# A change to a kernel

A Trainium2 kernel in Tile for eight cores. Each change is traced through the code before it is run; then its result is given, and at the end why.

## The inputs

From the reference program:

~~~python
D_MODEL = 1024
BATCH = 1
SEQ = 1024
DEPTH = 2
CHUNK = 64
N_META = 16
HEAD_DIM = 64
N_GROUPS = 4
GROUP_W = D_MODEL // N_GROUPS
MIX_W = N_GROUPS * GROUP_W
CONV_K = 3
SWA_HEADS = GROUP_W // HEAD_DIM
SWA_KV_HEADS = SWA_HEADS // 2
SWA_GQA = SWA_HEADS // SWA_KV_HEADS
SWA_WINDOW = 128
SWA_WIN_CHUNKS = SWA_WINDOW // CHUNK
ROPE_THETA = 500000.0
ROPE_DIMS = HEAD_DIM // 4
RET_HEADS = GROUP_W // HEAD_DIM
RET_THETA = 10000.0
RET_EPS = 1e-6
RWKV_HEADS = GROUP_W // HEAD_DIM
DECAY_LORA = 32
A_LORA = 32
V_LORA = 32
G_LORA = 64
RWKV_GN_EPS = 64e-5
D_FF = 256 * round(8 * D_MODEL / 3 / 256)
LN_EPS = 1e-5
ALPHA = (2 * DEPTH) ** 0.25
BETA = (8 * DEPTH) ** -0.25
CONV_P = 3 * GROUP_W
SWA_P = SWA_HEADS * HEAD_DIM + 2 * SWA_KV_HEADS * HEAD_DIM
RET_P = 4 * GROUP_W
RWKV_SIZES = (GROUP_W, GROUP_W, GROUP_W, DECAY_LORA, A_LORA, G_LORA)
RWKV_P = sum(RWKV_SIZES)
IN_SIZES = (CONV_P, SWA_P, RET_P, RWKV_P)
IN_P = sum(IN_SIZES)
~~~

The reference program's inputs, by name, type and shape, before any split over the cores:

~~~text
x: bfloat16 [1, 1024, 1024]
meta_tokens: bfloat16 [16, 1024]
ln_in_g: bfloat16 [1024]
ln_in_b: bfloat16 [1024]
w_in: bfloat16 [2, 1024, 3200]
conv_w: bfloat16 [2, 3, 256]
swa_sinks: bfloat16 [2, 4]
rwkv_mu: bfloat16 [2, 896]
rwkv_w0: bfloat16 [2, 256]
rwkv_w_up: bfloat16 [2, 32, 256]
rwkv_a0: bfloat16 [2, 256]
rwkv_a_up: bfloat16 [2, 32, 256]
rwkv_g_up: bfloat16 [2, 64, 256]
rwkv_k_k: bfloat16 [2, 256]
rwkv_k_a: bfloat16 [2, 256]
rwkv_r_k: bfloat16 [2, 4, 64]
rwkv_gn_w: bfloat16 [2, 256]
rwkv_gn_b: bfloat16 [2, 256]
rwkv_v0: bfloat16 [1, 256]
rwkv_v_down: bfloat16 [1, 256, 32]
rwkv_v_up: bfloat16 [1, 32, 256]
w_out: bfloat16 [2, 1024, 1024]
ln1_g: bfloat16 [2, 1024]
ln1_b: bfloat16 [2, 1024]
ffn_w_up: bfloat16 [2, 1024, 5632]
ffn_conv_w: bfloat16 [2, 3, 5632]
ffn_w_down: bfloat16 [2, 2816, 1024]
ln2_g: bfloat16 [2, 1024]
ln2_b: bfloat16 [2, 1024]
~~~

## The kernel

This version passes the check below. Parts that the changes do not touch are left out, as marked.

~~~python
import ml_dtypes
import numpy as np
import concourse.bass as bass
from concourse import mybir
BF = mybir.dt.bfloat16
F32 = mybir.dt.float32
AF = mybir.ActivationFunctionType
OP = mybir.AluOpType
AX = mybir.AxisListType
DBG = None
NT = 144
PF = 16
ALPHA = 4.0 ** 0.25
GROUPS = [list(range(8))]
LEVELS = (4, 8, 16, 32, 64)
NEG = -1e30
RING = 10
DECAY = -float(np.exp(-0.5)) * 0.5
def input_shard_spec():
    return {}
def _gammas():
    return 1.0 - 2.0 ** (-5.0 - np.arange(4, dtype=np.float64))
def _pack(parts):
    off, cols = {}, []
    pos = 0
    for name, a in parts:
        a = np.asarray(a, np.float32).reshape(128, -1)
        off[name] = (pos, a.shape[1])
        pos += a.shape[1]
        cols.append(a)
    return off, np.concatenate(cols, axis=1)
# ... lines 32 to 116 left out
        mask = np.full((128, 256), NEG)
# ... lines 118 to 124 left out
        rc = np.zeros((128, 2, 9))
# ... lines 126 to 136 left out
        soff, sm = _pack([("m0", m0), ("m1", 1.0 - m0), ("rc", rc), ("bm", bm),
                          ("eps", np.full((128, 1), 1e-5)), ("epsr", np.full((128, 1), 1e-6)),
                          ("epsg", np.full((128, 1), 64e-5)),
                          ("kb", np.full((128, 1), 0.5 * np.log(65536.0) + np.log(0.5)))])
        smalls.append(sm)
    return off, np.stack(tabs), soff, np.stack(smalls)
def kernel(tc, ins, outs):
    nc = tc.nc
    V, S, G, T = nc.vector, nc.scalar, nc.gpsimd, nc.tensor
    out = outs[0]
    coff, ctab = _const_table()
    toff, ttab, soff, stab = _core_tables()
# ... lines 149 to 155 left out
    prev_v = nc.vector.snap((pid_v + 7) % 8)
    def dep(inst, on):
        tc.add_manual_dep(inst.ins, on.ins.name, mybir.DependencyInfo(mybir.DependencyClass.Sync, mybir.DependencyReason.DATA), reason="hold")
    def after(inst, *deps):
        for d in deps:
            if d is not None:
                tc.add_manual_dep(inst.ins, d.ins.name, mybir.DependencyInfo(mybir.DependencyClass.NoSync, mybir.DependencyReason.DATA), reason="table order")
        return inst
    from contextlib import ExitStack
    with ExitStack() as es:
        cp = es.enter_context(tc.sbuf_pool(name="const", bufs=1))
        wp = es.enter_context(tc.sbuf_pool(name="wts", bufs=1))
        ap = es.enter_context(tc.sbuf_pool(name="act", bufs=1))
        pp = es.enter_context(tc.psum_pool(name="pp", bufs=1))
        NB = {"bk": 3, "bs": 2, "acc": 3}
        def bank(dt=F32, tag="bk"):
            if dt == F32:
                return pp.tile([128, 512], F32, name=tag, tag=tag, bufs=NB[tag])
            return pp.tile([128, 1024], BF, name=tag + "b", tag=tag, bufs=NB[tag])
        def abank():
            return bank(F32, "acc")[:, 0:3 * NT].rearrange("p (a t) -> p a t", t=NT)
        ALIAS = {}
# ... lines 178 to 198 left out
        def at(name, shape, dt=BF, bufs=1):
            tag, bufs = ALIAS.get(name, (name, bufs))
            return ap.tile(shape, dt, name=name, tag=tag, bufs=bufs)
        def dump(name, t):
            if DBG is not None:
                DBG(nc, name, t)
        le0 = S.preload_act_table_set("natural_log_exp_and_others")
        xa_ = wp.tile([128, 4096], BF, name="wring", tag="wring", bufs=RING)
# ... lines 207 to 209 left out
        sm = cp.tile([128, stab.shape[2]], F32, name="sm")
        cbi = cp.tile([128, 128], BF, name="cbi")
        cb = cp.tile([128, ctab.shape[1] - 128], BF, name="cb")
        tb = cp.tile([128, ttab.shape[2]], BF, name="tb")
        lor = cp.tile([128, 2, 6, 128], BF, name="lor")
        vdn = cp.tile([128, 2, 32], BF, name="vdn")
        vup = cp.tile([32, 256], BF, name="vup")
        G.memset(lor[:], 0.0)
        ident = cbi[:]
        S.dma_start(out=cbi[:], in_=ctab_d[:, 0:128])
        nc.sync.dma_start(out=sm[:], in_=stab_d[bass.ds(pid_s, 1), :, :].rearrange("a p f -> p (a f)"))
        nc.sync.dma_start(out=xm[16:32, :], in_=ins["x"][0, bass.ds(prev_s * 128 + 112, 16), :])
        def C(name):
            o, n = coff[name]
            return ident if name == "ident" else cb[:, o - 128:o - 128 + n]
        def SM(name, k=0):
            o, n = soff[name]
            return sm[:, o + k:o + k + 1]
        def TB(name):
            o, n = toff[name]
            return tb[:, o:o + n]
# ... lines 231 to 241 left out
        def load_params(nm_, rows, eng):
# ... lines 243 to 251 left out
            pc = cp.tile([128, n], F32, name=f"prm{nm_}")
# ... lines 253 to 256 left out
        S.dma_start(out=xm[0:16, :], in_=ins["meta_tokens"][:, :])
        prm["A"] = load_params("A", rowsA, [nc.sync, S])
        def PR(l, nm, k=0, n=1):
            t, base, per = pinfo[nm]
            o = base + per * l + k
            return prm[t][:, o:o + n]
        wdma = []
        def wload(out_, in_):
            d = nc.sync.dma_start(out=out_, in_=in_)
            if len(wdma) >= 2:
                dep(d, wdma[-2])
            wdma.append(d)
        def chunk():
            return wp.tile([128, 4096], BF, name="wring", tag="wring", bufs=RING)
        class Cols:
            def __init__(self, src, lo, n, eng):
                self.parts = []
                for c0 in range(0, n, 512):
                    cw = min(512, n - c0)
                    v = chunk()[:, 0:8 * cw].rearrange("p (k n) -> p k n", k=8)
                    wload(v, src[:, :, lo + c0:lo + c0 + cw])
                    self.parts.append(v)
            def __call__(self, k, m):
                return self.parts[m // 4][:, k, 128 * (m % 4):128 * (m % 4) + 128]
        wts = []
# ... lines 282 to 312 left out
        sel = cp.tile([32, 16], BF, name="sel")
# ... lines 314 to 316 left out
        for src, n, c0 in ((xt, 128, PF), (xm, 32, 0)):
# ... lines 318 to 338 left out
            for k in range(8):
                if n == 128:
                    o_, i_ = hb[:, k, c0:c0 + n], pt[:, 128 * k:128 * k + n]
                else:
                    o_, i_ = hb[:, k, 0:16], ptf[:, 16 * k:16 * k + 16]
                if k % 2 == 0:
                    V.tensor_scalar(o_, i_, PR(0, "lni_g", k), PR(0, "lni_b", k), OP.mult, OP.add)
                else:
                    S.activation(o_, i_, AF.Identity, bias=PR(0, "lni_b", k), scale=PR(0, "lni_g", k))
        tset["th"] = after(S.preload_act_table_set("exp_and_others"), last)
        dump("hb0", hb)
        drv = []
        for l in range(2):
            d = cp.tile([128, 20], F32, name=f"drv{l}")
# ... lines 353 to 358 left out
        scan1 = cp.tile([128, 2, NT], F32, name="scan1")
# ... lines 360 to 363 left out
        for s in LEVELS:
            for p in range(2):
                Xz[s, p] = cp.tile([128, 2, 128], BF, name=f"Xz{s}{p}")
                G.memset(Xz[s, p][:], 0.0)
        gbd = cp.tile([128, 8, 2, 128], BF, name="gbd")
        G.memset(gbd[:], 0.0)
        sbd = cp.tile([128, 2, 2, 128], BF, name="sbd")
        G.memset(sbd[:], 0.0)
        vB = cp.tile([128, 128], BF, name="vB")
        G.memset(vB[:], 0.0)
        ka = cp.tile([128, 2, 256], BF, name="ka")
        G.memset(ka[:], 0.0)
        xs1 = cp.tile([128, 464], BF, name="xs1")
        G.memset(xs1[:], 0.0)
        u_ = cp.tile([128, 2, NT + 2], F32, name="cu")
        G.memset(u_[:], 0.0)
        prm["B"] = load_params("B", rowsB, [G])
        fr = at("frow", [66, 4, 128])
        G.dma_start(out=fr[:], in_=ins["ffn_conv_w"].rearrange("l k (r f) -> (l k r) f", f=128).rearrange("(a b) f -> b a f", a=4))
        fcw = cp.tile([128, 264], F32, name="fcw")
        pt = bank(BF, "bs")
        for q in range(4):
            T.transpose(pt[:, 66 * q:66 * q + 66], fr[:, q, :], ident[0:66, 0:66])
        V.tensor_copy(fcw[:], pt[:, 0:264])
        G.dma_start(out=vdn[:], in_=ins["rwkv_v_down"][0].rearrange("(j p) r -> p j r", p=128))
        G.dma_start(out=vup[:], in_=ins["rwkv_v_up"][0])
        V.tensor_scalar(drv[1][:, 15:17], PR(0, "v0", 0, 2), 0.5, None, OP.mult)
        snk = cp.tile([128, 8], F32, name="snk")
        snb = at("snb", [128, 8])
        G.dma_start(out=snb[:], in_=ins["swa_sinks"][:, :].flatten().partition_broadcast(128))
        V.tensor_copy(snk[:], snb[:])
        def inproj(w, tiles, hb, tag="bk", cuts=((0, NT),)):
            b = bank(F32, tag)
            bv = b[:, 0:3 * NT].rearrange("p (a t) -> p a t", t=NT)
            for c0, c1 in cuts:
                for a, m in enumerate(tiles):
                    for k in range(8):
                        T.matmul(bv[:, a, c0:c1], w(k, m), hb[:, k, c0:c1], start=(k == 0), stop=(k == 7), skip_group_check=True)
            return bv
        def bc(x, n):
            return x.unsqueeze(1).to_broadcast([x.shape[0], n, x.shape[1]])
        def v2(b):
            return b[:, 0:2 * NT].rearrange("p (a t) -> p a t", t=NT)
        vfirst = cp.tile([128, 2, NT], F32, name="vfirst")
        def halo(h, held):
            tl = at("tl", [128, 16], BF, 1)
            V.tensor_copy(tl[:].rearrange("p (k t) -> p k t", t=2), h[:, :, NT - 2:NT])
            rv = at("rvh", [128, 8, 16], BF, 1)
            with tc.collective(replica_groups=GROUPS, shared_outs=[rv[:]], sems=1) as cc:
                (recv,) = cc.sems
                inc = cc.remote_dma_broadcast_einops(rv[:], tl[:], remote_sem=recv, repeat="R p t -> S p R t")
                cc.wait_inc(recv, inc, acquire=[rv[:]])
            t1 = at("t1h", [128, 8, 2], BF, 1)
            got = V.tensor_scalar(t1[:], rv[:, bass.ds(prev_v, 1), :].rearrange("p a (k t) -> p (a k) t", t=2), SM("m1"), None, OP.mult)
            V.scalar_tensor_tensor(h[:, :, PF - 2:PF], h[:, :, PF - 2:PF], SM("m0"), t1[:], OP.mult, OP.add)
            dep(wdma[held], got)
        def layernorm(l, nm, accs, hin, hout, pre):
            sb_ = at("lns", [128, 8, NT], BF, 2)
            sq = at("lnq", [128, 8, NT], BF, 2)
            stt = bank()
            mn, ms = stt[:, 0:NT], stt[:, NT:2 * NT]
            for b in range(3):
                n = 3 if b < 2 else 2
                sl = slice(3 * b, 3 * b + n)
                V.scalar_tensor_tensor(sb_[:, sl, :], hin[:, sl, :], ALPHA, accs[b][:, 0:n, :], OP.mult, OP.add)
                S.activation(sq[:, sl, :], sb_[:, sl, :], AF.Square)
            for k in range(8):
                T.matmul(mn, C("lmean"), sb_[:, k, :], start=(k == 0), stop=(k == 7))
            for k in range(8):
                T.matmul(ms, C("lmean"), sq[:, k, :], start=(k == 0), stop=(k == 7))
            m2 = at("lnm2", [128, NT], F32, 1)
            S.activation(m2[:], mn, AF.Square)
            var = at("lnvar", [128, NT], F32, 1)
            V.tensor_tensor(var[:], ms, m2[:], OP.subtract)
            mb = at("lnmb", [128, NT], BF, 1)
            V.tensor_copy(mb[:], mn)
            for q in range(4):
                V.tensor_tensor(sb_[:, 2 * q:2 * q + 2], sb_[:, 2 * q:2 * q + 2], bc(mb[:], 2), OP.subtract)
            lg = at("lnlg", [128, NT], F32, 1)
            after(S.activation(lg[:], var[:], AF.Ln, bias=SM("eps")), pre)
            rs = at("lnrs", [128, NT], BF, 1)
            S.activation(rs[:], lg[:], AF.Exp, scale=-0.5)
            for q in range(4):
                V.tensor_tensor(sb_[:, 2 * q:2 * q + 2], sb_[:, 2 * q:2 * q + 2], bc(rs[:], 2), OP.mult)
                for k in (2 * q, 2 * q + 1):
                    if k in (0, 2, 4):
                        last = S.activation(hout[:, k, :], sb_[:, k, :], AF.Identity, bias=PR(l, nm + "_b", k), scale=PR(l, nm + "_g", k))
                    else:
                        (V if k >= 6 else G).tensor_scalar(hout[:, k, :], sb_[:, k, :], PR(l, nm + "_g", k), PR(l, nm + "_b", k), OP.mult, OP.add)
            return last
        def prefix(src, name):
            t = at("px_" + name, [128, 2, PF])
            G.tensor_copy(t[:], src[:, :, 0:PF])
            return t[:].rearrange("p j t -> p (j t)")
        def meta_tok(src, tag):
            b = bank(BF, tag)
            bv = b[0:32, 0:128].rearrange("r (p f) -> r p f", p=2)
            T.transpose(b[0:32, 0:128], src, ident)
            return bv
        def main_tok(srcs, tag):
            b = bank(BF, tag)
            for a, (src, j) in enumerate(srcs):
                T.transpose(b[:, 128 * a:128 * a + 128], src[:, j, PF:NT], ident)
            return b
        HV = [slice(0, 64), slice(64, 128)]
        for l in range(2):
            w = wts[l]
            dv = drv[l]
            ym = at("ym", [128, 8, NT], BF, 1)
            xs2 = at("xs2", [128, 3, 2, 64], BF, 1)
            xr1 = at("xr1", [128, 8, 464], BF, 1)
            xr2 = at("xr2", [128, 8, 384], BF, 1)
            pr = at("pr", [128, 7, NT], F32)
            for tl in ((6, 2, 3), (0, 1), (4, 5)):
                bv = inproj(w["r"], tl, hb, "bk", ((PF, NT), (0, PF)))
                for a, m in enumerate(tl):
                    S.activation(pr[:, m, :], bv[:, a, :], AF.Identity, scale=dv[:, m:m + 1])
                    V.scalar_tensor_tensor(pr[:, m, 1:NT], bv[:, a, 0:NT - 1], PR(l, "mu", m), pr[:, m, 1:NT], OP.mult, OP.add)
            rr, kk_, vv = pr[:, 0:2, :], pr[:, 2:4, :], pr[:, 4:6, :]
            tanhs = []
            def tanh(*a, **k):
                tanhs.append(after(S.activation(*a, AF.Tanh, **k), tset["th"]))
            xa = at("xa", [128, NT])
            tanh(xa[0:32, :], pr[0:32, 6, :])
# ... lines 488 to 490 left out
            V.tensor_scalar(xa[64:128, :], sgx[64:128, :], 0.5, 0.5, OP.mult, OP.add)
            lw, la, lg = bank(), bank(F32, "bs"), bank(F32, "bs")
            for q, b in enumerate((lw, la, lg)):
                for j in range(2):
# ... lines 495 to 503 left out
            if l == 1:
                v0b = at("v0b", [128, 2, NT])
                G.tensor_copy(v0b[:], vv)
                b = bank(F32, "bs")
                for j in range(2):
                    T.matmul(b[0:32, 0:NT], vdn[:, j, :], v0b[:, j, :], start=(j == 0), stop=(j == 1))
# ... lines 510 to 529 left out
            P_ = at("P_", [128, 2, NT], F32)
# ... lines 531 to 537 left out
            PX = at("PX", [128, 2, NT], F32)
# ... lines 539 to 595 left out
            MS = {}
# ... lines 597 to 604 left out
            def blk(x, s, e):
                return x.rearrange("q j (b e s) -> q j b e s", e=2, s=s)[:, :, :, e, :]
# ... lines 607 to 668 left out
            VT = at("VT", [128, 2, 128])
            KH = at("KH", [128, 2, 128])
            BH = at("BH", [128, 2, 128])
            R_ = at("R_", [128, 2, 2, 128])
# ... lines 673 to 695 left out
            AM = at("AM", [32, 2, 4, 32])
# ... lines 697 to 705 left out
            MB = at("MB", [32, 2, 2, 32])
# ... lines 707 to 717 left out
            MA = at("MA", [32, 2, 2, 32])
# ... lines 719 to 724 left out
            MT = at("MT", [32, 2, 2, 32], BF, 2)
            for a in range(2):
                V.tensor_tensor(MT[:, :, a], bv[:, :, a], MB[:, :, 1 - a], OP.add)
            for si in range(2):
# ... lines 729 to 732 left out
                XM = at("XM", [32, 2, 32], BF, 2)
# ... lines 734 to 741 left out
                MT = MT2
            VM = at("VM", [32, 2, 64])
            KM = at("KM", [32, 2, 2, 64])
            BM = at("BM", [32, 2, 2, 64])
# ... lines 746 to 752 left out
            RM = at("RM", [32, 2, 64])
# ... lines 754 to 758 left out
            UM = at("UM", [32, 2, 64])
# ... lines 760 to 777 left out
            cbx = at("cbx", [128, 6, NT])
            def evac(dst, src, **k):
                with tc.high_priority():
                    S.activation(dst, src, AF.Identity, **k)
# ... lines 782 to 795 left out
            Z_ = at("Z_", [128, 2, 2, 128])
# ... lines 797 to 810 left out
            for p in range(2):
                sl = HV[p]
                for j in range(2):
                    T.matmul(gv[sl, j, :], Z_[:, p, j, 0:64], BH[:, j, sl], start=True, stop=True)
            for p in range(2):
                sl = HV[p]
                for j in range(2):
                    T.matmul(hv[sl, j, :], KH[:, j, sl], VT[:, j, sl], start=True, stop=False, skip_group_check=True)
                    T.matmul(hv[sl, j, :], BH[:, j, sl], Z_[:, p, j, 64:128], start=False, stop=True, skip_group_check=True)
            for j in range(2):
                V.scalar_tensor_tensor(xs2[:, 0, j, :], gv[:, j, :], eR[:, j:j + 1], dg[:, j, :], OP.mult, OP.add)
            S.activation(xs2[:, 1], hv, AF.Identity)
            cosa, sina = TB("cosa"), TB("sina")
            b = bank(F32, "acc")
            bw = b[:, 0:3 * NT].rearrange("p (a t) -> p a t", t=NT)
            for a in range(3):
                T.matmul(bw[:, a, :], C("rota"), qs[:, a, :], start=True, stop=True)
            rs3 = at("rs3", [128, 3, NT])
            V.tensor_tensor(rs3[:], bw, bc(sina, 3), OP.mult)
            G.tensor_tensor(qs[:], qs[:], bc(cosa, 3), OP.mult)
            V.tensor_tensor(qs[:], qs[:], rs3[:], OP.add)
            b = bank(BF, "acc")
            T.transpose(b[:, 0:128], vs_[:, PF:NT], ident)
            T.transpose(b[0:16, 128:256], vs_[:, 0:PF], ident)
            vO = at("vO", [128, 128])
            S.activation(vO[:], b[:, 0:128], AF.Identity)
            vMt = at("vMt", [16, 128])
            S.activation(vMt[:], b[0:16, 128:256], AF.Identity)
            G.tensor_copy(xs1[:, 256:320], qs[:, 2, NT - 64:NT])
            G.tensor_copy(xs1[:, 320:336], qs[:, 2, 0:PF])
            G.tensor_copy(xs1[64:128, 336:464], vO[64:128, :])
            G.tensor_copy(xs1[0:16, 336:464], vMt[:])
            cosr, sinr = TB("cosr"), TB("sinr")
            rk_ = at("rk_", [128, 4, NT])
            for half in (1, 0):
                qh_ = qk[:, 2 * half:2 * half + 2, :]
                b = bank(F32, "acc")
                for j in range(2):
                    T.matmul(v2(b)[:, j, :], C("rotr"), qk[:, 2 * half + j, :], start=True, stop=True)
                V.tensor_tensor(rk_[:, 2 * half:2 * half + 2, :], v2(b), bc(sinr, 2), OP.mult)
                G.tensor_tensor(qh_, qh_, bc(cosr, 2), OP.mult)
                V.tensor_tensor(qh_, qh_, rk_[:, 2 * half:2 * half + 2, :], OP.add)
            qr_, kr_ = qk[:, 0:2, :], qk[:, 2:4, :]
            kh2 = at("kh2", [128, 2, NT])
            V.tensor_tensor(kh2[:], kr_, C("kdec").rearrange("p (j t) -> p j t", j=2), OP.mult)
            VR = at("VR", [128, 2, 128])
            KR = at("KR", [128, 2, 128])
            b = main_tok([(vt_, 0), (vt_, 1), (kh2, 0), (kh2, 1)], "acc")
            S.activation(VR[:].rearrange("p j f -> p (j f)"), b[:, 0:256], AF.Identity)
            S.activation(KR[:].rearrange("p j f -> p (j f)"), b[:, 256:512], AF.Identity)
            VRM = at("VRM", [32, 2, 64])
            S.activation(VRM[:], meta_tok(prefix(vt_, "vt"), "acc"), AF.Identity)
            KRM = at("KRM", [32, 2, 2, 64])
            mtk = meta_tok(prefix(kh2, "kh2"), "acc")
            for j in range(2):
                S.activation(KRM[:, :, j, :], mtk, AF.Identity, scale=SM("bm", j)[0:32])
            br = bank(F32, "acc")
            rv_ = br[:, 0:128].rearrange("q (j f) -> q j f", j=2)
            rm_ = br[:, 128:256].rearrange("q (j f) -> q j f", j=2)
            for p in range(2):
                sl = HV[p]
                for j in range(2):
                    T.matmul(rv_[sl, j, :], KR[:, j, sl], VR[:, j, sl], start=True, stop=True)
            for p in range(2):
                sl = HV[p]
                for j in range(2):
                    T.matmul(rm_[sl, j, :], KRM[:, p, j, :], VRM[:, p, :], start=True, stop=True)
            S.activation(xs1[:, 0:256], br[:, 0:256], AF.Identity)
            with tc.collective(replica_groups=GROUPS, shared_outs=[xr1[:], xr2[:]], sems=2) as cc:
# ... lines 880 to 882 left out
                cc.wait_inc(r2, inc2, acquire=[xr2[:]])
                cc.wait_inc(r1, inc1, acquire=[xr1[:]])
            S.activation(gg[:], v2(lg), AF.Identity)
            V.tensor_tensor(ar[:, :, 1, PF:NT], rr[:, :, PF:NT], e3[:, :, PF:NT], OP.mult)
            for p in range(2):
# ... lines 888 to 890 left out
                for j in range(2):
                    T.matmul(bv[:, 0, j, :], bt[sl, j, PF:NT], ar[sl, j, 1, PF:NT], start=True, stop=True)
                    T.matmul(bv[:, 1, j, :], kt[sl, j, PF:NT], ar[sl, j, 1, PF:NT], start=True, stop=True)
                V.tensor_tensor(AT[p][:, 1], bv[:, 0], bc(C("m2")[:, 128:256], 2), OP.mult)
                V.tensor_tensor(KT[p][:, 1], bv[:, 1], bc(C("m2")[:, 128:256], 2), OP.mult)
            bq = bank(F32, "bs")
            qv = bq[:, 0:256].rearrange("q (j t) -> q j t", j=2)
            for j in range(2):
                T.matmul(qv[:, j, :], ident, ar[:, j, 1, PF:NT], start=True, stop=False, skip_group_check=True)
                for p in range(2):
                    T.matmul(qv[HV[p], j, :], Z_[:, p, j, 0:64], AT[p][:, 1, j, :], start=False, stop=True, skip_group_check=True)
            QT = at("QT", [128, 2, 128])
            for j in range(2):
# ... lines 904 to 906 left out
            for p in range(2):
                sl = HV[p]
                T.matmul(yv[sl, :, 0:PF], VM[:, p, :], AM[:, p, 3, :], start=True, stop=False, skip_group_check=True)
                T.matmul(yv[sl, :, 0:PF], UM[:, p, :], AM[:, p, 1, :], start=False, stop=False, skip_group_check=True)
                for j in range(2):
                    T.matmul(yv[sl, j, PF:NT], VT[:, j, sl], KT[p][:, 1, j, :], start=False, stop=False, skip_group_check=True)
                    T.matmul(yv[sl, j, PF:NT], Z_[:, p, j, 64:128], AT[p][:, 1, j, :], start=False, stop=False, skip_group_check=True)
            xv2 = xr2[:].rearrange("p r (a j f) -> p r a j f", a=3, j=2)
            with tc.high_priority():
                for c0, c1 in ((0, 2), (2, 7)):
                    got = V.tensor_copy(gbd[HV[0], c0:c1, :, HV[0]], xv2[HV[0], c0:c1, 0])
                    if c0 == 0:
                        dep(wdma[w["if"] + (2 if l == 0 else 2)], got)
                    gotS = S.activation(gbd[HV[1], c0:c1, :, HV[1]], xv2[HV[1], c0:c1, 0], AF.Identity)
                    if c0 == 0:
                        Sc = at("Sc", [128, 8, 2, 64])
                        got = V.tensor_copy(Sc[:, 0], xv2[:, 0, 2])
                b = bank()
                for c in range(7):
                    bv = b[:, 128 * (c % 4):128 * (c % 4) + 128].rearrange("q (j f) -> q j f", j=2)
                    for j in range(2):
                        lc = T.matmul(bv[:, j, :], gbd[:, c, j, :], Sc[:, c, j, :], start=True, stop=True)
                        if c == 0:
                            fc = lc
                    V.tensor_tensor(Sc[:, c + 1], bv, xv2[:, c, 1], OP.add)
                for p in range(2):
                    sl = HV[p]
                    V.tensor_copy(sbd[sl, 0, :, sl], Sc[sl, bass.ds(pid_v, 1), :, :].rearrange("q a j f -> q (a j) f"))
            rkk = at("rkk", [128, 2, NT])
            for j in range(2):
                V.scalar_tensor_tensor(rkk[:, j, :], rr[:, j, :], PR(l, "r_k", j), k2[:, j, :], OP.mult, OP.mult)
            bb = bank(F32, "bs")
            for j in range(2):
                T.matmul(v2(bb)[:, j, :], C("bones"), rkk[:, j, :], start=True, stop=True)
            bon = at("bon", [128, 2, NT])
            after(V.tensor_tensor(bon[:], v2(bb), vb[:], OP.mult), got)
            gq = at("gq", [128, 2, NT])
            for j in range(2):
# ... lines 945 to 947 left out
            tg = at("tg", [128, 2, NT], F32)
            after(S.activation(tg[:], gc[:], AF.Exp, scale=-1.0), le)
            after(S.activation(tg[:], tg[:], AF.Ln, bias=1.0), le)
            after(S.activation(tg[:], tg[:], AF.Exp, scale=-1.0), le)
            G.tensor_tensor(gr[:], gc[:], tg[:], OP.mult)
            qh2 = at("qh2", [128, 2, NT])
            G.tensor_tensor(qh2[:], qr_, C("qdec").rearrange("p (j t) -> p j t", j=2), OP.mult)
            rmk = C("retmask").rearrange("q (p x) -> q p x", p=2)
            sT = []
            for p in range(2):
                sl = HV[p]
                b = bank(F32, "acc")
                for j in range(2):
                    T.matmul(b[:, 128 * j:128 * j + 128], kr_[sl, j, PF:NT], qr_[sl, j, PF:NT], start=True, stop=True)
# ... lines 962 to 967 left out
            for p in range(2):
                sl = HV[p]
                b = bank(F32, "acc")
                T.matmul(b[0:32, 0:32], krp[sl, :], qrp[sl, :], start=True, stop=True)
                after(V.tensor_tensor(sTm[:, p, :], b[0:32, 0:32], rmm[:, p, :], OP.mult), got)
            G.tensor_tensor(u_[:, :, 2:NT + 2], cbx[:, 2:4, :], cbx[:, 4:6, :], OP.mult)
            cv = at("cv", [128, 3, 2, NT])
            for q in range(3):
                for j in range(2):
                    S.activation(cv[:, q, j, :], u_[:, j, q:NT + q], AF.Identity, scale=PR(l, "conv", 2 * q + j))
            G.tensor_tensor(cv[:, 0], cv[:, 0], cv[:, 1], OP.add)
            G.tensor_tensor(cv[:, 0], cv[:, 0], cv[:, 2], OP.add)
            G.tensor_tensor(ym[:, 0:2, :], cbx[:, 0:2, :], cv[:, 0], OP.mult)
            b = bank(F32, "acc")
            T.matmul(b[:, 0:NT], C("swap"), qs[:, 2, :], start=True, stop=True)
            G.tensor_copy(ka[:, 0, 128:256], qs[:, 2, PF:NT])
            after(S.activation(ka[:, 1, 128:256], b[:, PF:NT], AF.Identity), gotS)
            ksw = at("ksw", [128, PF])
            after(V.tensor_copy(ksw[:], b[:, 0:PF]), got)
            sink = snk[:, 4 * l:4 * l + 4].rearrange("q (j p) -> q p j", j=2)
            def softmax(s, n, name, pe, p):
                mx = at(f"{name}mx{p}", [128, 2], F32)[0:n]
                V.tensor_reduce(mx, s, AX.X, OP.max)
                V.tensor_tensor(mx, mx, sink[0:n, p], OP.max)
                nm = at(f"{name}nm{p}", [128, 2], F32)[0:n]
                V.tensor_scalar(nm, mx, -1.0, None, OP.mult)
                es_ = at(f"{name}es{p}", [128, 2], F32)[0:n]
                V.tensor_tensor(es_, sink[0:n, p], mx, OP.subtract)
                l1 = after(S.activation(es_, es_, AF.Exp), le)
                su = at(f"{name}su{p}", [128, 2], F32)[0:n]
                for j in range(2):
                    l1 = after(S.activation(pe[:, j, :], s[:, j, :], AF.Exp, bias=nm[:, j:j + 1], accum_out=su[:, j:j + 1]), le)
                V.tensor_tensor(su, su, es_, OP.add)
                V.reciprocal(su, su)
                for j in range(2):
                    V.tensor_scalar(pe[:, j, :], pe[:, j, :], su[:, j:j + 1], None, OP.mult)
                return l1
            sk4 = sink[0:16]
            mm = at("smm", [16, 2, 2], F32)
            mmf = mm[:].rearrange("q p j -> q (p j)")
            sd = at("smd", [16, 4, 17], F32)
            sms = []
            for p in range(2):
                sl = HV[p]
                b = bank(F32, "acc")
                for j in range(2):
                    T.matmul(b[0:16, 16 * j:16 * j + 16], qs[sl, j, 0:PF], (qs[sl, 2, 0:PF] if p == j else ksw[sl, :]), start=True, stop=True)
                sms.append(b[0:16, 0:32].rearrange("q (a k) -> q a k", k=16))
                V.tensor_reduce(mm[:, p], sms[p], AX.X, OP.max)
            V.tensor_tensor(mm[:], mm[:], sk4, OP.max)
            for p in range(2):
                V.tensor_tensor(sd[:, 2 * p:2 * p + 2, 0:16], sms[p], mm[:, p].unsqueeze(2).to_broadcast([16, 2, 16]), OP.subtract)
            V.tensor_tensor(sd[:, :, 16].rearrange("q (p j) -> q p j", p=2), sk4, mm[:], OP.subtract)
            exs = [after(S.activation(sd[:], sd[:], AF.Exp), le)]
            V.tensor_reduce(mmf, sd[:], AX.X, OP.add)
            V.reciprocal(mmf, mmf)
            pem = at("smpe", [16, 4, 16])
            V.tensor_tensor(pem[:], sd[:, :, 0:16], mmf.unsqueeze(2).to_broadcast([16, 4, 16]), OP.mult)
            b = bank(BF, "acc")
            for a in range(4):
                T.transpose(b[0:16, 16 * a:16 * a + 16], pem[:, a, :], ident[0:16, 0:16])
            PTm = at("PTm", [16, 2, 2, 16])
            V.tensor_copy(PTm[:].rearrange("q p j t -> q (p j t)"), b[0:16, 0:64])
            b = bank(F32, "acc")
            for p in range(2):
                for j in range(2):
                    T.matmul(b[HV[p], 16 * j:16 * j + 16], vMt[:, 64 * j:64 * j + 64], PTm[:, p, j, :], start=True, stop=True)
            S.activation(ym[:, 2:4, 0:PF], b[:, 0:32].rearrange("q (j t) -> q j t", j=2), AF.Identity)
            accs = [abank() for _ in range(3)]
            def outproj(ks, first=False, final=False):
                for b_ in range(3):
                    for k in ks:
                        for o in range(3 * b_, min(8, 3 * b_ + 3)):
                            mo = T.matmul(accs[b_][:, o % 3, :], w["o"](k, o), ym[:, k, :], start=(first and k == ks[0] and o % 3 == 0), stop=(final and k == ks[-1]), skip_group_check=True)
                            if first:
                                after(mo, fc)
            outproj((0, 1), first=True)
            def headnorm(y, eps, name, gate):
                y2 = at(name + "y2", [128, 2, NT])
                S.activation(y2[:], y, AF.Square)
                yq = at(name + "yq", [128, 2, NT])
                V.tensor_tensor(yq[:], y, gate[:], OP.mult)
                b2 = bank()
                for j in range(2):
                    T.matmul(v2(b2)[:, j, :], C("bmean"), y2[:, j, :], start=True, stop=True)
                var = at(name + "var", [128, 2, NT], F32)
                after(S.activation(var[:], v2(b2), AF.Ln, bias=eps), le)
                rs = at(name + "rs", [128, 2, NT])
                last = S.activation(rs[:], var[:], AF.Exp, scale=-0.5)
                return yq, rs, last
            with tc.high_priority():
                for j in range(2):
                    T.matmul(yv[:, j, PF:NT], sbd[:, 0, j, :], QT[:, j, :], start=False, stop=(j == 1), skip_group_check=True)
                yq, rs, ex1 = headnorm(yv, SM("epsg"), "rw", gq)
                V.tensor_tensor(yq[:], yq[:], rs[:], OP.mult)
                V.tensor_tensor(ym[:, 6:8, :], yq[:], bon[:], OP.add)
            V.tensor_copy(ka[:, 0, 64:128], xr1[:, bass.ds(prev_v, 1), 256:320].rearrange("p a t -> p (a t)"))
            V.tensor_copy(ka[:, 0, 0:16], xr1[:, 0, 320:336])
            V.tensor_copy(vB[64:128, :], xr1[64:128, bass.ds(prev_v, 1), 336:464].rearrange("p a t -> p (a t)"))
            V.tensor_copy(vB[0:16, :], xr1[0:16, 0, 336:464])
            b = bank(F32, "bs")
            T.matmul(b[:, 0:128], C("swap"), ka[:, 0, 0:128], start=True, stop=True)
            S.activation(ka[:, 1, 0:128], b[:, 0:128], AF.Identity)
            pe = at("sxpe", [128, 2, 2, 256])
            for p in range(2):
                sl = HV[p]
                b = bank(F32, "bs")
                bv = b[:].rearrange("q (j k) -> q j k", j=2)
                for j in range(2):
                    src = ka[:, 0 if p == j else 1, :]
                    T.matmul(bv[:, j, :], ident, TB("mask"), start=True, stop=False)
                    T.matmul(bv[:, j, :], qs[sl, j, PF:NT], src[sl, :], start=False, stop=True)
                exs.append(softmax(bv, 128, "sx", pe[:, p], p))
            PT = at("PT", [128, 2, 2, 2, 128])
            for hf in range(2):
                b = bank(BF, "bs")
                for p in range(2):
                    for j in range(2):
                        T.transpose(b[:, 256 * p + 128 * j:256 * p + 128 * j + 128], pe[:, p, j, 128 * hf:128 * hf + 128], ident)
                if hf == 0:
                    V.tensor_copy(PT[:, hf].rearrange("q p j t -> q (p j t)"), b[:, 0:512])
                else:
                    S.activation(PT[:, hf].rearrange("q p j t -> q (p j t)"), b[:, 0:512], AF.Identity)
            bo = bank(F32, "bs")
            for p in range(2):
                sl = HV[p]
                for j in range(2):
                    js = slice(64 * j, 64 * j + 64)
                    T.matmul(bo[sl, 128 * j:128 * j + 128], vB[:, js], PT[:, 0, p, j, :], start=True, stop=False, skip_group_check=True)
                    T.matmul(bo[sl, 128 * j:128 * j + 128], vO[:, js], PT[:, 1, p, j, :], start=False, stop=True, skip_group_check=True)
            S.activation(ym[:, 2:4, PF:NT], bo[:, 0:256].rearrange("q (j t) -> q j t", j=2), AF.Identity)
            outproj((2, 3))
            rc = soff["rc"][0]
            rx = xr1[:, :, 0:256].rearrange("p r (a j f) -> p r a j f", a=2, j=2)
            Sr = at("Sr", [128, 2, 8, 64], F32)
            rcv = sm[:, rc:rc + 18].rearrange("q (j s) -> q j s", j=2)
            for j in range(2):
                G.tensor_tensor(Sr[:, j, 0:7], rx[:, 0:7, 0, j, :], rcv[:, j, 0:7].unsqueeze(2).to_broadcast([128, 7, 64]), OP.mult)
            G.tensor_tensor(Sr[:, :, 7], rx[:, 0, 1], rcv[:, :, 8].unsqueeze(2).to_broadcast([128, 2, 64]), OP.mult)
            for n_ in (4, 2, 1):
                G.tensor_tensor(Sr[:, :, 0:n_], Sr[:, :, 0:n_], Sr[:, :, n_:2 * n_], OP.add)
            for p in range(2):
                sl = HV[p]
                G.tensor_copy(sbd[sl, 1, :, sl], Sr[sl, :, 0])
            br_ = bank()
            ov = v2(br_)
            for p in range(2):
                sl = HV[p]
                T.matmul(ov[sl, :, 0:PF], VRM[:, p, :], sTm[:, p, :], start=True, stop=False, skip_group_check=True)
                for j in range(2):
                    T.matmul(ov[sl, j, PF:NT], VR[:, j, sl], sT[p][:, j, :], start=False, stop=False, skip_group_check=True)
            for j in range(2):
                after(T.matmul(ov[:, j, PF:NT], sbd[:, 1, j, :], qh2[:, j, PF:NT], start=False, stop=(j == 1), skip_group_check=True), lc)
            yq, rs, ex2 = headnorm(ov, SM("epsr"), "rt", gr)
            V.tensor_tensor(ym[:, 4:6, :], yq[:], rs[:], OP.mult)
            outproj((4, 5))
            outproj((6, 7), final=True)
            dump(f"ym{l}", ym)
            h1 = at("h1", [128, 8, NT], BF, 1)
            lx = layernorm(l, "ln1", accs, hb, h1, le)
            si_set = after(S.preload_act_table_set("silu_and_others"), lx, ex1, ex2, *exs)
            halo(h1, w["if"] + 11)
            dump(f"h1{l}", h1)
            accs = [abank() for _ in range(3)]
            silus = []
            for i in range(11):
                for q in range(2):
                    m = 2 * i + q
                    b = bank(F32, "bs" if m % 5 in (1, 3) else "bk")
                    bv = v2(b)
                    for c0, c1 in (((PF, NT), (0, PF)) if m < 3 else ((0, NT),)):
                        for hf in range(2):
                            for k in range(8):
                                T.matmul(bv[:, hf, c0:c1], w["u"][i][:, k, hf, 128 * q:128 * q + 128], h1[:, k, c0:c1], start=(k == 0), stop=(k == 7), skip_group_check=True)
                    cz = at("cz", [128, 2, NT], F32, 3)
                    for hf in range(2):
                        c_ = 132 * l + 22 * hf + m
                        S.activation(cz[:, hf, :], bv[:, hf, :], AF.Identity, scale=fcw[:, 88 + c_:89 + c_])
                        V.scalar_tensor_tensor(cz[:, hf, 1:NT], bv[:, hf, 0:NT - 1], fcw[:, 44 + c_:45 + c_], cz[:, hf, 1:NT], OP.mult, OP.add)
                        V.scalar_tensor_tensor(cz[:, hf, 2:NT], bv[:, hf, 0:NT - 2], fcw[:, c_:c_ + 1], cz[:, hf, 2:NT], OP.mult, OP.add)
                    sg = at("sg", [128, NT], F32, 3)
                    silus.append(after(S.activation(sg[:], cz[:, 1, :], AF.Silu), si_set))
                    hid = at("hid", [128, NT], BF, 4)
                    G.tensor_tensor(hid[:], sg[:], cz[:, 0, :], OP.mult)
                    for o in range(8):
                        T.matmul(accs[o // 3][:, o % 3, :], w["d"][m // 4][:, m % 4, 128 * o:128 * o + 128], hid[:], start=(m == 0 and o % 3 == 0), stop=(m == 21), skip_group_check=True)
            hb = at(f"hb{l + 1}", [128, 8, NT])
            le2 = after(S.preload_act_table_set("natural_log_exp_and_others"), *silus)
            lx = layernorm(l, "ln2", accs, h1, hb, le2)
            if l == 0:
                tset["th"] = after(S.preload_act_table_set("exp_and_others"), lx)
                halo(hb, wts[1]["io"])
            dump(f"hn{l}", hb)
# ... lines 1161 to 1175 left out
~~~

## The check

Each version is built for the chip and then run in the instruction-level simulator with its race detector on. The run must end, and the outputs must be finite and agree with the reference within bounds. A version can fail by a data race, a semaphore race, a deadlock, NaN or inf, wrong values, a read of memory that it has not written, or a refusal by the build. The simulator fills memory that was never written with NaN and refuses most reads of bytes that still belong to an earlier tile. Tile gives a tile its slot at its first write; tiles of one tag take their slots in the order in which the code first writes them, while other ready work may be reordered; a deadlock over slots is found when the kernel is built.

## Change 1, to the kernel above

~~~diff
--- before.py
+++ after.py
@@ -371,9 +371,9 @@
         G.memset(sbd[:], 0.0)
         vB = cp.tile([128, 128], BF, name="vB")
         G.memset(vB[:], 0.0)
-        ka = cp.tile([128, 2, 256], BF, name="ka")
+        ka = cp.tile([128, 2, 128], BF, name="ka")
         G.memset(ka[:], 0.0)
-        xs1 = cp.tile([128, 464], BF, name="xs1")
+        xs1 = cp.tile([128, 544], BF, name="xs1")
         G.memset(xs1[:], 0.0)
         u_ = cp.tile([128, 2, NT + 2], F32, name="cu")
         G.memset(u_[:], 0.0)
@@ -471,7 +471,7 @@
             dv = drv[l]
             ym = at("ym", [128, 8, NT], BF, 1)
             xs2 = at("xs2", [128, 3, 2, 64], BF, 1)
-            xr1 = at("xr1", [128, 8, 464], BF, 1)
+            xr1 = at("xr1", [128, 8, 544], BF, 1)
             xr2 = at("xr2", [128, 8, 384], BF, 1)
             pr = at("pr", [128, 7, NT], F32)
             for tl in ((6, 2, 3), (0, 1), (4, 5)):
@@ -836,10 +836,16 @@
             S.activation(vO[:], b[:, 0:128], AF.Identity)
             vMt = at("vMt", [16, 128])
             S.activation(vMt[:], b[0:16, 128:256], AF.Identity)
+            b = bank(F32, "acc")
+            T.matmul(b[:, 0:NT], C("swap"), qs[:, 2, :], start=True, stop=True)
+            ksw = at("ksw", [128, NT])
+            S.activation(ksw[:], b[:, 0:NT], AF.Identity)
             G.tensor_copy(xs1[:, 256:320], qs[:, 2, NT - 64:NT])
-            G.tensor_copy(xs1[:, 320:336], qs[:, 2, 0:PF])
-            G.tensor_copy(xs1[64:128, 336:464], vO[64:128, :])
-            G.tensor_copy(xs1[0:16, 336:464], vMt[:])
+            G.tensor_copy(xs1[:, 320:384], ksw[:, NT - 64:NT])
+            G.tensor_copy(xs1[:, 384:400], qs[:, 2, 0:PF])
+            G.tensor_copy(xs1[:, 400:416], ksw[:, 0:PF])
+            G.tensor_copy(xs1[64:128, 416:544], vO[64:128, :])
+            G.tensor_copy(xs1[0:16, 416:544], vMt[:])
             cosr, sinr = TB("cosr"), TB("sinr")
             rk_ = at("rk_", [128, 4, NT])
             for half in (1, 0):
@@ -926,8 +932,6 @@
                     bv = b[:, 128 * (c % 4):128 * (c % 4) + 128].rearrange("q (j f) -> q j f", j=2)
                     for j in range(2):
                         lc = T.matmul(bv[:, j, :], gbd[:, c, j, :], Sc[:, c, j, :], start=True, stop=True)
-                        if c == 0:
-                            fc = lc
                     V.tensor_tensor(Sc[:, c + 1], bv, xv2[:, c, 1], OP.add)
                 for p in range(2):
                     sl = HV[p]
@@ -978,12 +982,15 @@
             G.tensor_tensor(cv[:, 0], cv[:, 0], cv[:, 1], OP.add)
             G.tensor_tensor(cv[:, 0], cv[:, 0], cv[:, 2], OP.add)
             G.tensor_tensor(ym[:, 0:2, :], cbx[:, 0:2, :], cv[:, 0], OP.mult)
-            b = bank(F32, "acc")
-            T.matmul(b[:, 0:NT], C("swap"), qs[:, 2, :], start=True, stop=True)
-            G.tensor_copy(ka[:, 0, 128:256], qs[:, 2, PF:NT])
-            after(S.activation(ka[:, 1, 128:256], b[:, PF:NT], AF.Identity), gotS)
-            ksw = at("ksw", [128, PF])
-            after(V.tensor_copy(ksw[:], b[:, 0:PF]), got)
+            sbk = []
+            for p in range(2):
+                sl = HV[p]
+                b = bank(F32, "bs")
+                bv = b[:].rearrange("q (j k) -> q j k", j=2)
+                T.matmul(bv, ident, bc(TB("mask"), 2), start=True, stop=False, skip_group_check=True)
+                for j in range(2):
+                    T.matmul(bv[:, j, 128:256], qs[sl, j, PF:NT], (qs[sl, 2, PF:NT] if p == j else ksw[sl, PF:NT]), start=False, stop=False, skip_group_check=True)
+                sbk.append(bv)
             sink = snk[:, 4 * l:4 * l + 4].rearrange("q (j p) -> q p j", j=2)
             def softmax(s, n, name, pe, p):
                 mx = at(f"{name}mx{p}", [128, 2], F32)[0:n]
@@ -1011,7 +1018,7 @@
                 sl = HV[p]
                 b = bank(F32, "acc")
                 for j in range(2):
-                    T.matmul(b[0:16, 16 * j:16 * j + 16], qs[sl, j, 0:PF], (qs[sl, 2, 0:PF] if p == j else ksw[sl, :]), start=True, stop=True)
+                    T.matmul(b[0:16, 16 * j:16 * j + 16], qs[sl, j, 0:PF], (qs[sl, 2, 0:PF] if p == j else ksw[sl, 0:PF]), start=True, stop=True)
                 sms.append(b[0:16, 0:32].rearrange("q (a k) -> q a k", k=16))
                 V.tensor_reduce(mm[:, p], sms[p], AX.X, OP.max)
             V.tensor_tensor(mm[:], mm[:], sk4, OP.max)
@@ -1040,8 +1047,7 @@
                         for o in range(3 * b_, min(8, 3 * b_ + 3)):
                             mo = T.matmul(accs[b_][:, o % 3, :], w["o"](k, o), ym[:, k, :], start=(first and k == ks[0] and o % 3 == 0), stop=(final and k == ks[-1]), skip_group_check=True)
                             if first:
-                                after(mo, fc)
-            outproj((0, 1), first=True)
+                                after(mo, lo_)
             def headnorm(y, eps, name, gate):
                 y2 = at(name + "y2", [128, 2, NT])
                 S.activation(y2[:], y, AF.Square)
@@ -1061,22 +1067,39 @@
                 yq, rs, ex1 = headnorm(yv, SM("epsg"), "rw", gq)
                 V.tensor_tensor(yq[:], yq[:], rs[:], OP.mult)
                 V.tensor_tensor(ym[:, 6:8, :], yq[:], bon[:], OP.add)
-            V.tensor_copy(ka[:, 0, 64:128], xr1[:, bass.ds(prev_v, 1), 256:320].rearrange("p a t -> p (a t)"))
-            V.tensor_copy(ka[:, 0, 0:16], xr1[:, 0, 320:336])
-            V.tensor_copy(vB[64:128, :], xr1[64:128, bass.ds(prev_v, 1), 336:464].rearrange("p a t -> p (a t)"))
-            V.tensor_copy(vB[0:16, :], xr1[0:16, 0, 336:464])
-            b = bank(F32, "bs")
-            T.matmul(b[:, 0:128], C("swap"), ka[:, 0, 0:128], start=True, stop=True)
-            S.activation(ka[:, 1, 0:128], b[:, 0:128], AF.Identity)
+            rc = soff["rc"][0]
+            rx = xr1[:, :, 0:256].rearrange("p r (a j f) -> p r a j f", a=2, j=2)
+            Sr = at("Sr", [128, 2, 8, 64], F32)
+            rcv = sm[:, rc:rc + 18].rearrange("q (j s) -> q j s", j=2)
+            for j in range(2):
+                G.tensor_tensor(Sr[:, j, 0:7], rx[:, 0:7, 0, j, :], rcv[:, j, 0:7].unsqueeze(2).to_broadcast([128, 7, 64]), OP.mult)
+            G.tensor_tensor(Sr[:, :, 7], rx[:, 0, 1], rcv[:, :, 8].unsqueeze(2).to_broadcast([128, 2, 64]), OP.mult)
+            for n_ in (4, 2, 1):
+                G.tensor_tensor(Sr[:, :, 0:n_], Sr[:, :, 0:n_], Sr[:, :, n_:2 * n_], OP.add)
+            for p in range(2):
+                sl = HV[p]
+                G.tensor_copy(sbd[sl, 1, :, sl], Sr[sl, :, 0])
+            br_ = bank()
+            ov = v2(br_)
+            for p in range(2):
+                sl = HV[p]
+                T.matmul(ov[sl, :, 0:PF], VRM[:, p, :], sTm[:, p, :], start=True, stop=False, skip_group_check=True)
+                for j in range(2):
+                    T.matmul(ov[sl, j, PF:NT], VR[:, j, sl], sT[p][:, j, :], start=False, stop=False, skip_group_check=True)
+            for j in range(2):
+                lo_ = after(T.matmul(ov[:, j, PF:NT], sbd[:, 1, j, :], qh2[:, j, PF:NT], start=False, stop=(j == 1), skip_group_check=True), lc)
+            yq, rs, ex2 = headnorm(ov, SM("epsr"), "rt", gr)
+            V.tensor_tensor(ym[:, 4:6, :], yq[:], rs[:], OP.mult)
+            V.tensor_copy(ka[:, :, 64:128], xr1[:, bass.ds(prev_v, 1), 256:384].rearrange("p a (h t) -> p (a h) t", h=2))
+            V.tensor_copy(ka[:, :, 0:16], xr1[:, 0, 384:416].rearrange("p (h t) -> p h t", h=2))
+            V.tensor_copy(vB[64:128, :], xr1[64:128, bass.ds(prev_v, 1), 416:544].rearrange("p a t -> p (a t)"))
+            V.tensor_copy(vB[0:16, :], xr1[0:16, 0, 416:544])
             pe = at("sxpe", [128, 2, 2, 256])
             for p in range(2):
                 sl = HV[p]
-                b = bank(F32, "bs")
-                bv = b[:].rearrange("q (j k) -> q j k", j=2)
-                for j in range(2):
-                    src = ka[:, 0 if p == j else 1, :]
-                    T.matmul(bv[:, j, :], ident, TB("mask"), start=True, stop=False)
-                    T.matmul(bv[:, j, :], qs[sl, j, PF:NT], src[sl, :], start=False, stop=True)
+                bv = sbk[p]
+                for j in range(2):
+                    T.matmul(bv[:, j, 0:128], qs[sl, j, PF:NT], ka[sl, 0 if p == j else 1, 0:128], start=False, stop=(j == 1), skip_group_check=True)
                 exs.append(softmax(bv, 128, "sx", pe[:, p], p))
             PT = at("PT", [128, 2, 2, 2, 128])
             for hf in range(2):
@@ -1096,32 +1119,10 @@
                     T.matmul(bo[sl, 128 * j:128 * j + 128], vB[:, js], PT[:, 0, p, j, :], start=True, stop=False, skip_group_check=True)
                     T.matmul(bo[sl, 128 * j:128 * j + 128], vO[:, js], PT[:, 1, p, j, :], start=False, stop=True, skip_group_check=True)
             S.activation(ym[:, 2:4, PF:NT], bo[:, 0:256].rearrange("q (j t) -> q j t", j=2), AF.Identity)
-            outproj((2, 3))
-            rc = soff["rc"][0]
-            rx = xr1[:, :, 0:256].rearrange("p r (a j f) -> p r a j f", a=2, j=2)
-            Sr = at("Sr", [128, 2, 8, 64], F32)
-            rcv = sm[:, rc:rc + 18].rearrange("q (j s) -> q j s", j=2)
-            for j in range(2):
-                G.tensor_tensor(Sr[:, j, 0:7], rx[:, 0:7, 0, j, :], rcv[:, j, 0:7].unsqueeze(2).to_broadcast([128, 7, 64]), OP.mult)
-            G.tensor_tensor(Sr[:, :, 7], rx[:, 0, 1], rcv[:, :, 8].unsqueeze(2).to_broadcast([128, 2, 64]), OP.mult)
-            for n_ in (4, 2, 1):
-                G.tensor_tensor(Sr[:, :, 0:n_], Sr[:, :, 0:n_], Sr[:, :, n_:2 * n_], OP.add)
-            for p in range(2):
-                sl = HV[p]
-                G.tensor_copy(sbd[sl, 1, :, sl], Sr[sl, :, 0])
-            br_ = bank()
-            ov = v2(br_)
-            for p in range(2):
-                sl = HV[p]
-                T.matmul(ov[sl, :, 0:PF], VRM[:, p, :], sTm[:, p, :], start=True, stop=False, skip_group_check=True)
-                for j in range(2):
-                    T.matmul(ov[sl, j, PF:NT], VR[:, j, sl], sT[p][:, j, :], start=False, stop=False, skip_group_check=True)
-            for j in range(2):
-                after(T.matmul(ov[:, j, PF:NT], sbd[:, 1, j, :], qh2[:, j, PF:NT], start=False, stop=(j == 1), skip_group_check=True), lc)
-            yq, rs, ex2 = headnorm(ov, SM("epsr"), "rt", gr)
-            V.tensor_tensor(ym[:, 4:6, :], yq[:], rs[:], OP.mult)
+            outproj((0, 1), first=True)
+            outproj((6, 7))
             outproj((4, 5))
-            outproj((6, 7), final=True)
+            outproj((2, 3), final=True)
             dump(f"ym{l}", ym)
             h1 = at("h1", [128, 8, NT], BF, 1)
             lx = layernorm(l, "ln1", accs, hb, h1, le)
~~~

### Trace

1. The hunks, in order.
 - `ka` shrinks to `[128, 2, 128]`; `xs1` grows from 464 to 544 columns.
 - `xr1` grows from `[128, 8, 464]` to `[128, 8, 544]`.
 - A "swap" matmul into an "acc" bank and a copy to `ksw` `[128, NT]` come before the `xs1` fills; the `xs1` columns are renumbered.
 - `fc` is removed.
 - The swap block after the conv is removed. Two "bs" banks `sbk` are opened there, with mask and own-key scores.
 - The meta scores read `ksw[sl, 0:PF]`.
 - `outproj` orders itself after `lo_`; its first call moves.
 - The retention block (`Sr`, `br_`, `headnorm(ov…)`) moves ahead of the `ka`/`vB` fills; the halo swap matmul goes; the scores add only columns 0:128.
 - `outproj` runs (0,1), (6,7), (4,5), (2,3).

2. `xs1` layout. Filled columns: 0:256 (retention state), 256:320 (`qs`, last 64), 320:384 (`ksw`, last 64), 384:400, 400:416, 416:544. The widths 256+64+64+16+16+128 come to 544, with no overlap. `vO[64:128, :]` and `vMt` are 128 wide, matching 416:544. Rows 16 to 63 of 416:544 come from `G.memset(xs1[:], 0.0)`, so nothing unwritten is sent. The broadcast lines are left out; the shared output is `xr1[:]`, whose per-rank width is also 544.

3. Readers of `xr1`. `rx` takes 0:256 as before. `ka[:, :, 64:128]` takes 256:384 of the previous rank, split with h=2: h=0 is 256:320 (`qs`), h=1 is 320:384 (`ksw`). The result is `[128, 2, 64]` on both sides. `ka[:, :, 0:16]` takes 384:416 of rank 0, halves 384:400 and 400:416, `[128, 2, 16]`. `vB` takes 416:544 in both lines. Every index agrees with its writer.

4. Does `ka[:, 1]` hold the same values as before? Formerly it was swap applied to `ka[:, 0]`; now each sender applies swap to its own `qs[:, 2, :]`, evacuates to bf16 and ships it. If "swap" exchanges partition halves, as its use implies, the bf16 result is unchanged; its table is left out, but either way the same linear map acts on the same bf16 columns, with the same rounding. Columns 16:64 stay zero from the memset, and swap of zero is zero.

5. `ksw` is written by one `S.activation` from `b[:, 0:NT]`, PSUM to SBUF, legal for that engine. Its readers are two GpSimd copies (SBUF only), the own-key matmuls `ksw[sl, PF:NT]` and the meta scores `ksw[sl, 0:PF]`. All follow the write in code. `qs` is final at that point: `V.tensor_tensor(qs[:], qs[:], rs3[:], OP.add)` precedes it. The new "acc" bank is released by that activation; its neighbours there are evacuated into `vO`, `vMt` and `rk_`, so the three slots keep turning.

6. The mask matmul. `bv` is `[128, 2, 256]`, 512 fp32, exactly one 2 KiB bank. `bc(TB("mask"), 2)` gives `[128, 2, 256]` with a zero middle step, 512 moving columns. The Trainium skill limits the moving operand to 128×512 and one output to one bank; both are met. It lists no prohibition of a zero step on that operand; a free-dimension access pattern is [step, count] pairs, so the operand is expressible.

7. Accumulation bits. Would a second start wipe the mask? Only the mask matmul has `start=True`; it clears the bank's bits, then sets all 512 columns in all four quadrants. The four later matmuls per bank all have `start=False`, so columns 128:256 and 0:128 of each j add once: mask + scores. The Trainium skill says a matmul without first_mm adds where the bit is set. Nothing else starts in that bank while the tile lives. The stop lands only on j==1's left half; `last_mm` has no effect on the chip, and `yv` already closes with `stop=(j == 1)` over part of its columns and then is read.

8. "bs" has two slots, and `sbk` now holds both from the conv to the softmax. Can anything between need a third? From the `sbk` loop to `exs.append(softmax(bv…` the printed banks are "acc" (meta scores, `pem` transposes, meta output), `headnorm`'s `bank()` ("bk") and `br_` ("bk"). No "bs" appears. Before it, `bq` is drained toward `QT` (lines partly left out) and `bb` by `bon`. If the hidden tag of `yv` were "bs", the second `sbk` would wait for `yv`'s readers, which need `sbd`, `QT` and `gq`, none of them derived from `sbk`. After the softmax reads, the two `PT` banks and then `bo` follow. No cycle.

9. "bk", three slots. Order: `yv` perhaps, the chain's `b`, `b2` for `yv`, `br_`, `b2` for `ov`, then `stt`. The old order was the same. `yv` is released by its Square and gate product, `br_` likewise. At most three are live.

10. "acc", three slots: `accs` takes all three, its first write now later. No other "acc" tile is written after `accs` until the FFN's own `accs`, which come after layernorm has read these. Step 8's meta banks all precede them.

11. `after(mo, lo_)`: `lo_` is assigned in the retention block, `after` returns its instruction, and `outproj` is called only later, so the closure finds it. `lo_` depends on `sbd`, `qh2`, `lc`, not on `accs`. The edge is NoSync between two TensorE instructions, forward only.

12. The start flags in `outproj`: `first` still goes with (0,1), at o%3==0 of each bank, and those run before the other pairs in code on the same accumulators. `ks[-1]` for the last call is 3. `ym[:, 2:4]` is complete: 0:PF from the meta output, PF:NT from `bo`. `ym[:, 4:6]` and `6:8` are written before their calls.

13. Removed ordering: `gotS`, `got` and `fc` hints were NoSync scheduling edges on `ka`, `ksw` and `outproj`; data order remains tracked by tile. `fc` has no other printed use. `ex2` and `exs` are still set before `si_set`. `sbd[:, 1]` is written before `lo_`'s matmul.

14. The second layer: `ka`, `xs1`, `vB` are rewritten after tracked reads. `xr1` is declared in `shared_outs`, as before.

15. Space: `xr1` +1280 B, `xs1` +160, `ka` −512, `ksw` +256, a net of 1184 B per partition. The total cannot be formed, since the tables and `ALIAS` are left out. `ALIAS` could also tie `Sr` or `ksw` to another tag; `Sr` dies at the `sbd` copies.

16. Weighing. No printed line yields a fault. The riskiest new access is the half-finished score bank kept open across the exchange; the single `start=True` over all 512 columns closes it, together with the absence of any "bs" write in between. What is left is the unseen space and alias lines. The forecast is that it passes.

Verdict before the run: it passes the check (chance of passing: 83 in 100).

### Result

The version passed the check.

## Why change 1 passed

A near version deadlocked:

~~~text
concourse.bass_interp.DeadlockException: Deadlock detected!
Tile bs_1455 (needed by I-1456, InstMatmult from kernel.py::1096) is waiting for a slot of tag 'bs' (without tag= or offset=, a tile's tag is its name) of pool 'pp' (bufs=2); all of that tag's slots are held by bs_1363, bs_1367.
Tile wring_183 (needed by I-185, InstDMACopy from kernel.py::265) is waiting for a slot of tag 'wring' (without tag= or offset=, a tile's tag is its name) of pool 'wts' (bufs=10); all of that tag's slots are held by wring_158, wring_160, wring_162, wring_165, wring_167, wring_170, wring_173, wring_175, wring_178, wring_181.
[cut]
~~~

From that version to this one (the hunks that bear on the fault; 2 others are left out):

~~~diff
--- before.py
+++ after.py
@@ -837,8 +837,14 @@
             vMt = at("vMt", [16, 128])
             S.activation(vMt[:], b[0:16, 128:256], AF.Identity)
+            b = bank(F32, "acc")
+            T.matmul(b[:, 0:NT], C("swap"), qs[:, 2, :], start=True, stop=True)
+            ksw = at("ksw", [128, NT])
+            S.activation(ksw[:], b[:, 0:NT], AF.Identity)
             G.tensor_copy(xs1[:, 256:320], qs[:, 2, NT - 64:NT])
-            G.tensor_copy(xs1[:, 320:336], qs[:, 2, 0:PF])
-            G.tensor_copy(xs1[64:128, 336:464], vO[64:128, :])
-            G.tensor_copy(xs1[0:16, 336:464], vMt[:])
+            G.tensor_copy(xs1[:, 320:384], ksw[:, NT - 64:NT])
+            G.tensor_copy(xs1[:, 384:400], qs[:, 2, 0:PF])
+            G.tensor_copy(xs1[:, 400:416], ksw[:, 0:PF])
+            G.tensor_copy(xs1[64:128, 416:544], vO[64:128, :])
+            G.tensor_copy(xs1[0:16, 416:544], vMt[:])
             cosr, sinr = TB("cosr"), TB("sinr")
             rk_ = at("rk_", [128, 4, NT])
@@ -977,8 +983,4 @@
             G.tensor_tensor(cv[:, 0], cv[:, 0], cv[:, 2], OP.add)
             G.tensor_tensor(ym[:, 0:2, :], cbx[:, 0:2, :], cv[:, 0], OP.mult)
-            b = bank(F32, "acc")
-            T.matmul(b[:, 0:NT], C("swap"), qs[:, 2, :], start=True, stop=True)
-            ksw = at("ksw", [128, NT])
-            after(S.activation(ksw[:], b[:, 0:NT], AF.Identity), gotS)
             sbk = []
             for p in range(2):
@@ -1089,11 +1091,8 @@
             yq, rs, ex2 = headnorm(ov, SM("epsr"), "rt", gr)
             V.tensor_tensor(ym[:, 4:6, :], yq[:], rs[:], OP.mult)
-            V.tensor_copy(ka[:, 0, 64:128], xr1[:, bass.ds(prev_v, 1), 256:320].rearrange("p a t -> p (a t)"))
-            V.tensor_copy(ka[:, 0, 0:16], xr1[:, 0, 320:336])
-            V.tensor_copy(vB[64:128, :], xr1[64:128, bass.ds(prev_v, 1), 336:464].rearrange("p a t -> p (a t)"))
-            V.tensor_copy(vB[0:16, :], xr1[0:16, 0, 336:464])
-            b = bank(F32, "bs")
-            T.matmul(b[:, 0:128], C("swap"), ka[:, 0, 0:128], start=True, stop=True)
-            S.activation(ka[:, 1, 0:128], b[:, 0:128], AF.Identity)
+            V.tensor_copy(ka[:, :, 64:128], xr1[:, bass.ds(prev_v, 1), 256:384].rearrange("p a (h t) -> p (a h) t", h=2))
+            V.tensor_copy(ka[:, :, 0:16], xr1[:, 0, 384:416].rearrange("p (h t) -> p h t", h=2))
+            V.tensor_copy(vB[64:128, :], xr1[64:128, bass.ds(prev_v, 1), 416:544].rearrange("p a t -> p (a t)"))
+            V.tensor_copy(vB[0:16, :], xr1[0:16, 0, 416:544])
             pe = at("sxpe", [128, 2, 2, 256])
             for p in range(2):
~~~

The tag `bs` has `NB = {"bk": 3, "bs": 2, "acc": 3}`, so two slots. The change opens both early, in `sbk`, and keeps them until `softmax` has read each one. The place most easily broken is any third first write to a `bs` tile in between. In the near version that write existed: `b = bank(F32, "bs")` with `T.matmul(b[:, 0:128], C("swap"), ka[:, 0, 0:128], ...)`, whose result filled `ka[:, 1, 0:128]`. The score matmuls that finish the `sbk` banks read `ka`, so the banks could not be released before the swap ran, and the swap could not get a bank before one was released.

The message fits: tile bs_1455, needed by the matmul at line 1096, which by the hunk header is the swap matmul, waits while bs_1363 and bs_1367 hold all slots. The message gives only names, but tiles of one tag are first written in code order and the two `sbk` tiles are the last `bs` tiles before the swap, so the holders are those two. The waiting `wring` tile is probably a consequence.

This version sends the swapped keys: `ksw` is made before the exchange in an "acc" bank, shipped by `G.tensor_copy(xs1[:, 320:384], ksw[:, NT - 64:NT])`, and read by `V.tensor_copy(ka[:, :, 64:128], ...)`. No `bs` tile is then first written between `sbk` and `softmax`. The deciding rule is that a slot stays held until every access to its tile is done; the message shows both slots held.

The trace in hindsight. Step 8 decided it: two `bs` slots, both held by `sbk`, and no printed third one before `softmax`. Its count stands.

Step 9's "The old order was the same" holds for the `bk` tiles: the chain's `b`, `b2` for `yv`, `br_`, `b2` for `ov` and `stt` came in that order before too, and only the place of `br_` and its `b2` relative to the softmax work moved.

Step 13 calls the removed hints "on `ka`, `ksw` and `outproj`", which matches the diff. Steps 4, 8 and 15 rested partly on left-out lines (the swap table, the tag of `yv`, the space total); the pass settles the slot and build-space doubts for the simulator. A run on a chip: not run.

To carry over. When a change holds every slot of a PSUM tag open across other work, list each first write to that tag up to the last read of the held tiles, and check that none of them feeds the instructions that release the slots.
